# A change to a kernel

A Trainium2 kernel in Tile for eight cores. Each change is traced through the code before it is run; then its result is given, and at the end why.

## The inputs

From the reference program:

~~~python
D_MODEL = 1024
BATCH = 1
SEQ = 512
DEPTH = 2
N_MIXERS = 2
N_NSA_LAYERS = (DEPTH + 1) // 2
N_FOX_LAYERS = DEPTH // 2
HEAD_DIM = 64
N_HEADS = D_MODEL // HEAD_DIM
HQ = N_HEADS * HEAD_DIM
NSA_GROUPS = 4
NSA_REP = N_HEADS // NSA_GROUPS
NSA_KV = NSA_GROUPS * HEAD_DIM
CMP_LEN = 32
CMP_STRIDE = 16
SEL_LEN = 64
N_SEL = 16
WINDOW = 512
PHI_HIDDEN = 256
Q_CHUNK = 64
N_BRANCH = 3
NSA_PROJ = HQ + 6 * NSA_KV + N_BRANCH * N_HEADS
FORCE_SCORE = 1e4
FOX_BLOCK = 128
FOX_PROJ = 3 * HQ + N_HEADS
D_FF = 2816
CONV_WIDTH = 3
ROPE_THETA = 10000.0
ALPHA = (2 * DEPTH) ** 0.25
BETA = (8 * DEPTH) ** -0.25
LN_EPS = 1e-5
kernel_name = "nsa_fox_interleaved_deepnorm_convffn"
_drawn_inputs = setup_float32
def setup_float32(seed: int = 0) -> dict:
    key = jax.random.key(0)
    ks = jax.random.split(key, 24)
    nrm = jax.random.normal
    f32 = jnp.float32
    NA, NF = N_NSA_LAYERS, N_FOX_LAYERS
    return {
        "x": nrm(ks[0], (BATCH, SEQ, D_MODEL), f32),
        "nsa_w_in": nrm(ks[1], (NA, D_MODEL, NSA_PROJ), f32) * D_MODEL ** -0.5,
        "nsa_b_gate": nrm(ks[2], (NA, N_BRANCH * N_HEADS), f32) * 0.1,
        "nsa_pe": nrm(ks[3], (NA, CMP_LEN, HEAD_DIM), f32) * 0.1,
        "nsa_phik_w1": nrm(ks[4], (NA, CMP_LEN * HEAD_DIM, PHI_HIDDEN), f32) * (CMP_LEN * HEAD_DIM) ** -0.5,
        "nsa_phik_b1": nrm(ks[5], (NA, PHI_HIDDEN), f32) * 0.02,
        "nsa_phik_w2": nrm(ks[6], (NA, PHI_HIDDEN, HEAD_DIM), f32) * PHI_HIDDEN ** -0.5,
        "nsa_phiv_w1": nrm(ks[7], (NA, CMP_LEN * HEAD_DIM, PHI_HIDDEN), f32) * (CMP_LEN * HEAD_DIM) ** -0.5,
        "nsa_phiv_b1": nrm(ks[8], (NA, PHI_HIDDEN), f32) * 0.02,
        "nsa_phiv_w2": nrm(ks[9], (NA, PHI_HIDDEN, HEAD_DIM), f32) * PHI_HIDDEN ** -0.5,
        "nsa_w_o": nrm(ks[10], (NA, HQ, D_MODEL), f32) * HQ ** -0.5 * BETA,
        "fox_w_in": nrm(ks[11], (NF, D_MODEL, FOX_PROJ), f32) * D_MODEL ** -0.5,
        "fox_b_f": jax.random.uniform(ks[12], (NF, N_HEADS), f32, 1.0, 5.0),
        "fox_w_o": nrm(ks[13], (NF, HQ, D_MODEL), f32) * HQ ** -0.5 * BETA,
        "ffn_w_up": nrm(ks[14], (DEPTH, D_MODEL, 2 * D_FF), f32) * D_MODEL ** -0.5,
        "ffn_conv_w": nrm(ks[15], (DEPTH, CONV_WIDTH, 2 * D_FF), f32) * CONV_WIDTH ** -0.5,
        "ffn_conv_b": nrm(ks[16], (DEPTH, 2 * D_FF), f32) * 0.02,
        "ffn_w_down": nrm(ks[17], (DEPTH, D_FF, D_MODEL), f32) * D_FF ** -0.5 * BETA,
        "ln1_g": 1.0 + nrm(ks[18], (DEPTH, D_MODEL), f32) * 0.02,
        "ln1_b": nrm(ks[19], (DEPTH, D_MODEL), f32) * 0.02,
        "ln2_g": 1.0 + nrm(ks[20], (DEPTH, D_MODEL), f32) * 0.02,
        "ln2_b": nrm(ks[21], (DEPTH, D_MODEL), f32) * 0.02,
    }
def setup_float32(seed=0):
    import zlib
    import numpy as np
    out = dict(_drawn_inputs(seed))
    spreads = {}
    factors = {'nsa_b_gate': 8.0,
     'nsa_pe': 5.609,
     'nsa_phik_w1': 2.995,
     'nsa_phik_b1': 58.251,
     'nsa_phik_w2': 2.926,
     'nsa_phiv_b1': 8.0,
     'ffn_conv_b': 6.115}
    for name, (base, spread) in spreads.items():
        noise = np.random.default_rng([zlib.crc32(name.encode()), seed]).standard_normal(out[name].shape)
        drawn = base * np.exp(spread * noise) if base else spread * noise
        out[name] = __import__('jax').numpy.asarray(drawn.astype(out[name].dtype))
    for name, factor in factors.items():
        out[name] = (out[name] * factor).astype(out[name].dtype)
    return out
def setup_inputs():
    return {k: jnp.asarray(v).astype(jnp.bfloat16) for k, v in setup_float32(0).items()}
~~~

## The kernel

This version passes the check below.

~~~python
import numpy as np
import ml_dtypes
import concourse.bass as bass
from concourse import mybir
BF = mybir.dt.bfloat16
F32 = mybir.dt.float32
I32 = mybir.dt.int32
ACT = mybir.ActivationFunctionType
ALU = mybir.AluOpType
AX = mybir.AxisListType.X
GROUPS = [list(range(8))]
ALPHA = 4.0 ** 0.25
NEG = -1.0e30
PARTS = [(0, 256), (256, 256)]
DEPTH = 3
def input_shard_spec():
    return {}
def _consts():
    q = np.arange(128)
    ident = np.eye(128, dtype=np.float32)
    mask = np.where(q[None, :] > q[:, None], NEG, 0.0).astype(np.float32)
    rot = np.zeros((128, 128), np.float32)
    for m in range(128):
        if m % 64 < 32:
            rot[m + 32, m] = -1.0
        else:
            rot[m - 32, m] = 1.0
    inv = 10000.0 ** (-np.arange(0, 64, 2, dtype=np.float64) / 64)
    ang = np.arange(512)[None, :] * np.tile(inv, 4)[:, None]
    cm = np.zeros((128, 4, 32), np.float32)
    for i in range(4):
        for b in range(32):
            cm[:, i, b] = np.where((b < 31) & (16 * b + 31 <= 128 * i + q), 0.0, NEG)
    triu = np.where(q[None, :] >= q[:, None], 1.0, 0.0).astype(np.float32)
    parts = [ident, mask, rot, np.cos(ang), np.sin(ang), cm.reshape(128, 128), triu]
    return np.concatenate(parts, axis=1).astype(ml_dtypes.bfloat16)
def kernel(tc, ins, outs):
    nc = tc.nc
    S, G, SY = nc.scalar, nc.gpsimd, nc.sync
    class Vector:
        held = False
        def __getattr__(self, name):
            def call(*a, **k):
                r = getattr(nc.vector, name)(*a, **k)
                return tc.keep_in_program_order(r) if self.held else r
            return call
    V = Vector()
    class T:
        @staticmethod
        def matmul(*a, **k):
            return tc.keep_in_program_order(nc.tensor.matmul(*a, **k))
        @staticmethod
        def transpose(*a, **k):
            return tc.keep_in_program_order(nc.tensor.transpose(*a, **k))
    out = outs[0][0]
    pid = nc.partition_id()
    grp = pid // 2
    cdram = nc.inline_tensor(_consts(), name="consts")
    W = [n // 8 for _, n in PARTS]
    with tc.sbuf_pool(name="c", bufs=1) as cp, tc.sbuf_pool(name="wk", bufs=2) as wk, \
            tc.psum_pool(name="big", bufs=5) as pbig, tc.psum_pool(name="acc", bufs=1) as pacc, \
            tc.psum_pool(name="sm", bufs=2) as psm:
        def t1(shape, dt, name, tag=None):
            return cp.tile(shape, dt, name=name, tag=tag or name)
        hist, paced = [], []
        gate_ = []
        def load(o, i):
            d = SY.dma_start(out=o, in_=i)
            if paced and len(hist) >= DEPTH:
                tc.add_manual_dep(d.ins, hist[-DEPTH].ins.name,
                                  mybir.DependencyInfo(mybir.DependencyClass.Sync, mybir.DependencyReason.DATA), reason="pace loads")
            if gate_:
                tc.add_manual_dep(d.ins, gate_.pop().ins.name,
                                  mybir.DependencyInfo(mybir.DependencyClass.Sync, mybir.DependencyReason.DATA), reason="late loads")
            hist.append(d)
        still = t1([128, 512], BF, "still")
        V.memset(still[:], 0.0)
        def warm(n, pool=pacc, tag="a"):
            ps = pool.tile([128, 512], F32, tag=tag, name="warm")
            for k in range(n):
                T.matmul(ps[:], still[:, 0:128], still[:], start=True, stop=True)
        xn = t1([128, 4, 1024], BF, "xn", "B")
        cst = t1([128, 1664], BF, "cst")
        SY.dma_start(out=cst[:, 0:128], in_=cdram[:, 0:128])
        for i in range(4):
            SY.dma_start(out=xn[:, i, :], in_=ins["x"][0, 128 * i:128 * i + 128, :])
        ident = cst[:, 0:128]
        mask = cst[:, 128:256]
        rot = cst[:, 256:384]
        cos = cst[:, 384:896]
        sin = cst[:, 896:1408]
        cmask = cst[:, 1408:1536].rearrange("p (i b) -> p i b", i=4)
        triu_b = cst[:, 1536:1664]
        win = ins["nsa_w_in"][0].rearrange("(k p) n -> p k n", p=128)
        wq = t1([128, 8, 128], BF, "wq")
        wk2 = t1([128, 8, 128], BF, "wk2")
        wv = t1([128, 8, 134], BF, "wv")
        wc = t1([128, 8, 128], BF, "wc")
        load(wc[:, :, 0:64], win[:, :, bass.ds(grp * 64 + 1024, 64)])
        load(wc[:, :, 64:128], win[:, :, bass.ds(grp * 64 + 1280, 64)])
        SY.dma_start(out=wq[:], in_=win[:, :, bass.ds(pid * 128, 128)])
        load(wk2[:, :, 0:64], win[:, :, bass.ds(grp * 64 + 1536, 64)])
        load(wk2[:, :, 64:128], win[:, :, bass.ds(grp * 64 + 2048, 64)])
        load(cst[:, 128:1664], cdram[:, 128:1664])
        w1 = t1([128, 32, 256], BF, "w1", "A")
        for hv, nm in ((0, "nsa_phik_w1"), (64, "nsa_phiv_w1")):
            for lo in (0, 16):
                load(w1[hv:hv + 64, lo:lo + 16], ins[nm][0].rearrange("(l d) h -> d l h", d=64)[:, lo:lo + 16])
            if hv == 0:
                load(wv[:, :, 0:64], win[:, :, bass.ds(grp * 64 + 1792, 64)])
                load(wv[:, :, 64:128], win[:, :, bass.ds(grp * 64 + 2304, 64)])
                load(wv[:, :, 128:134], win[:, :, bass.ds(pid * 6 + 2560, 6)])
        pe2 = t1([32, 128], BF, "pe2")
        for j in range(2):
            G.dma_start(out=pe2[:, 64 * j:64 * j + 64], in_=ins["nsa_pe"][0])
        rows = t1([68, 128], BF, "rows")
        G.dma_start(out=rows[64:66, :], in_=ins["nsa_phik_b1"][0].rearrange("(c p) -> c p", p=128))
        G.dma_start(out=rows[66:68, :], in_=ins["nsa_phiv_b1"][0].rearrange("(c p) -> c p", p=128))
        for n, nm in enumerate(["ln1_g", "ln1_b", "ln2_g", "ln2_b"]):
            G.dma_start(out=rows[16 * n:16 * n + 16, :], in_=ins[nm].rearrange("l (m p) -> (l m) p", p=128))
        w2k = t1([128, 2, 128], BF, "w2k")
        w2v = t1([128, 2, 64], BF, "w2v")
        for j in range(2):
            G.dma_start(out=w2k[:, :, 64 * j:64 * j + 64], in_=ins["nsa_phik_w2"][0].rearrange("(c p) d -> p c d", p=128))
        G.dma_start(out=w2v[:], in_=ins["nsa_phiv_w2"][0].rearrange("(c p) d -> p c d", p=128))
        bg = t1([1, 8], BF, "bg")
        G.dma_start(out=bg[:, 0:6], in_=ins["nsa_b_gate"][0:1, bass.ds(pid * 6, 6)])
        cvr = t1([16, 352], BF, "cvr")
        for hf in range(2):
            G.dma_start(out=cvr[8 * hf:8 * hf + 6, :],
                        in_=ins["ffn_conv_w"][:, :, bass.ds(pid * 352 + 2816 * hf, 352)].rearrange("l t n -> (l t) n"))
            G.dma_start(out=cvr[8 * hf + 6:8 * hf + 8, :], in_=ins["ffn_conv_b"][:, bass.ds(pid * 352 + 2816 * hf, 352)])
        G.dma_start(out=bg[:, 6:8], in_=ins["fox_b_f"][0:1, bass.ds(pid * 2, 2)])
        wo = [t1([128, 8, 1024], BF, "wo0"), None]
        wup = [t1([128, 8, 2, 352], BF, f"wup{l}") for l in range(2)]
        wdn = [t1([128, 3, 1024], BF, f"wdn{l}") for l in range(2)]
        fin = ins["fox_w_in"][0].rearrange("(k p) n -> p k n", p=128)
        fq = t1([128, 8, 128], BF, "fq")
        fk = t1([128, 8, 128], BF, "fk")
        fv = t1([128, 8, 130], BF, "fv")
        def load_wo(l):
            src = (ins["nsa_w_o"] if l == 0 else ins["fox_w_o"])[0].rearrange("(k p) n -> p k n", p=128)
            if l == 1:
                wo[1] = t1([128, 8, 1024], BF, "wo1", "A")
            for q in range(8):
                load(wo[l][:, q], src[:, q])
        def load_up(l):
            src = ins["ffn_w_up"][l].rearrange("(k p) n -> p k n", p=128)
            for q in range(2):
                for hf in range(2):
                    load(wup[l][:, 4 * q:4 * q + 4, hf, :], src[:, 4 * q:4 * q + 4, bass.ds(pid * 352 + 2816 * hf, 352)])
        def load_dn(l):
            src = ins["ffn_w_down"][l]
            for c in range(3):
                kk = 128 if c < 2 else 96
                load(wdn[l][0:kk, c, :], src[bass.ds(pid * 352 + 128 * c, kk), :])
        paced.append(True)
        load_wo(0)
        load_up(0)
        load_dn(0)
        def load_fox():
            load(fq[:], fin[:, :, bass.ds(pid * 128, 128)])
            load(fk[:], fin[:, :, bass.ds(pid * 128 + 1024, 128)])
            load(fv[:, :, 0:128], fin[:, :, bass.ds(pid * 128 + 2048, 128)])
            load(fv[:, :, 128:130], fin[:, :, bass.ds(pid * 2 + 3072, 2)])
        late = {"out1": load_fox, "up0": lambda: load_wo(1), "up1": lambda: (load_up(1), load_dn(1))}
        def when(what, d):
            if what in late:
                gate_.append(d)
                late.pop(what)()
        avg = t1([128, 128], BF, "avg")
        V.memset(avg[:], 1.0 / 1024)
        onesr = t1([1, 128], BF, "onesr")
        V.memset(onesr[:], 1.0)
        onesb = t1([128, 128], BF, "onesb")
        V.memset(onesb[:], 1.0)
        xT = t1([128, 8, 512], BF, "xT", "D")
        warm(6)
        for i in range(4):
            if i:
                warm(1)
            for hh in range(2):
                px = pbig.tile([128, 4, 128], BF, tag="b", name="px")
                for m in range(4):
                    T.transpose(px[:, m, :], xn[:, i, 128 * (4 * hh + m):128 * (4 * hh + m) + 128], ident)
                eng = V.tensor_copy if hh == 0 else S.copy
                eng(xT[:, 4 * hh:4 * hh + 4, 128 * i:128 * i + 128], px[:])
        par = t1([128, 68], F32, "par")
        peT = t1([128, 32], F32, "peT")
        cv = t1([128, 3, 16], F32, "cv")
        def par_prep():
            pt = psm.tile([128, 512], BF, tag="s", name="pt")
            T.transpose(pt[:, 0:68], rows[:, :], ident[0:68, 0:68])
            V.tensor_copy(par[:], pt[:, 0:68])
            for k in (0, 32):
                V.tensor_scalar(par[:, k:k + 16], par[:, k:k + 16], 0.375, None, ALU.mult)
        def pe_prep():
            pt2 = psm.tile([128, 512], BF, tag="s", name="pt2")
            T.transpose(pt2[:, 0:32], pe2[:, :], ident[0:32, 0:32])
            V.tensor_copy(peT[:], pt2[:, 0:32])
        def cv_prep():
            pt3 = psm.tile([128, 3, 16], BF, tag="s", name="pt3")
            for c in range(3):
                kk = 128 if c < 2 else 96
                T.transpose(pt3[0:kk, c, :], cvr[:, 128 * c:128 * c + kk], ident[0:16, 0:16])
            V.tensor_copy(cv[:, 0:2], pt3[:, 0:2])
            V.tensor_copy(cv[0:96, 2], pt3[0:96, 2])
        def lnp(n, l):
            return par[:, 16 * n + 8 * l:16 * n + 8 * l + 8]
        junk = t1([128, 2], F32, "junk")
        def preload(func, after):
            S.activation(junk[0:after.shape[0], 0:1], after, func)
        def exchange(pieces, stream, **pat):
            with tc.collective(replica_groups=GROUPS, shared_outs=[d for _, _, d in pieces], sems=len(pieces), stream=stream) as cc:
                incs = [cc.remote_dma_broadcast_einops(dst, src, remote_sem=sem, **pat) for (dst, src, _), sem in zip(pieces, cc.sems)]
                for (_, _, shared), sem, n in zip(pieces, cc.sems, incs):
                    cc.wait_inc(sem, n, acquire=[shared])
        HS = [slice(0, 64), slice(64, 128)]
        def row_max(qT, kd, i, negm):
            n = 128 * (i + 1)
            ps = [pbig.tile([128, 512], F32, tag="b", name="ps1") for _ in range(2)]
            for h in range(2):
                T.matmul(ps[h][:, 0:n], qT[HS[h], 128 * i:128 * i + 128], kd[HS[h], 0:n], start=True, stop=False)
            for h in range(2):
                T.matmul(ps[h][:, 128 * i:n], ident, mask, start=False, stop=True)
                V.tensor_reduce(negm[:, h:h + 1], ps[h][:, 0:n], AX, ALU.max, negate=True)
        def exps(qT, kd, i, negm):
            n = 128 * (i + 1)
            ps = [pbig.tile([128, 512], F32, tag="b", name="ps2") for _ in range(2)]
            for h in range(2):
                T.matmul(ps[h][:, 0:n].rearrange("p (j q) -> p j q", q=128), negm[:, h:h + 1].broadcast_to([128, 128]),
                         ident.unsqueeze(1).broadcast_to([128, i + 1, 128]), start=True, stop=False)
            for j in range(i + 1):
                for h in range(2):
                    T.matmul(ps[h][:, 128 * j:128 * j + 128], kd[HS[h], 128 * j:128 * j + 128],
                             qT[HS[h], 128 * i:128 * i + 128], start=False, stop=False)
            pp = []
            for h in range(2):
                T.matmul(ps[h][:, 128 * i:n], mask, ident, start=False, stop=True)
                e = wk.tile([128, 512], BF, tag="pp", name="pp", bufs=8)
                S.activation(e[:, 0:n], ps[h][:, 0:n], ACT.Exp, scale=0.125)
                pp.append(e)
            return pp
        def put_o(oT, oc, i):
            p, (t0, n) = next((k, pn) for k, pn in enumerate(PARTS) if pn[0] <= 128 * i < pn[0] + pn[1])
            pot = psm.tile([128, 128], BF, tag="s", name="pot")
            d = T.transpose(pot[:], oc[:].rearrange("p h d -> p (h d)"), ident)
            when(f"out{i}", d)
            S.copy(oT[p][:].rearrange("p s t -> p (s t)")[:, 128 * i - t0:128 * i - t0 + 128], pot[:])
        def ln_sum(ps, res, w):
            z = wk.tile([128, 8, w], F32, tag="z", name="z")
            V.scalar_tensor_tensor(z[:], res, ALPHA, ps, ALU.mult, ALU.add)
            zz = wk.tile([128, 8, 2, w], BF, tag="zz", name="zz")
            S.activation(zz[:, :, 1, :], z[:], ACT.Square)
            V.tensor_copy(zz[:, :, 0, :], z[:])
            return z, zz
        def ln_stat(zs, w):
            st = psm.tile([128, 2, w], F32, tag="s", name="st")
            for m in range(8):
                T.matmul(st[:], avg[:], zs[1][:, m], start=m == 0, stop=m == 7)
            return zs[0], st
        def ln(zs, g, b, w, name, want_f32=True, between=(), pool=False):
            others = iter(between)
            def other():
                for f in others:
                    f()
                    break
            z, st = zs
            sm = wk.tile([128, 5, w], F32, tag="sm", name="sm")
            mu, v, y, yy, t = (sm[:, k] for k in range(5))
            V.tensor_copy(mu, st[:, 0])
            V.tensor_tensor(v, mu, mu, ALU.mult)
            V.scalar_tensor_tensor(v, st[:, 1], 1e-5, v, ALU.add, ALU.subtract)
            (G if pool else V).tensor_tensor(z[:], z[:], mu.unsqueeze(1).broadcast_to([128, 8, w]), ALU.subtract)
            V.tensor_scalar(y.bitcast(I32), v.bitcast(I32), -0.5, 1597463007.0, ALU.mult, ALU.add)
            other()
            V.tensor_tensor(yy, y, y, ALU.mult)
            other()
            V.tensor_tensor(t, yy, v, ALU.mult)
            other()
            (G if pool else V).tensor_tensor(z[:], z[:], g.unsqueeze(2).broadcast_to([128, 8, w]), ALU.mult)
            V.scalar_tensor_tensor(t, t, -10.0 / 3.0, t, ALU.add, ALU.mult)
            other()
            V.scalar_tensor_tensor(y, t, 5.0, y, ALU.add, ALU.mult)
            hh = [slice(0, 4), slice(4, 8)]
            for h in hh:
                V.tensor_tensor(z[:, h], z[:, h], y.unsqueeze(1).broadcast_to([128, 4, w]), ALU.mult)
            xo = t1([128, 8, w], F32, "xo_" + name)
            xb = wk.tile([128, 8, w], BF, tag="xb", name="xb")
            for h in hh:
                d = V.tensor_tensor(xb[:, h], z[:, h], b[:, h].unsqueeze(2).broadcast_to([128, 4, w]), ALU.add)
            def keep():
                k = G.tensor_tensor(xo[:], z[:], b.unsqueeze(2).broadcast_to([128, 8, w]), ALU.add)
                tc.add_manual_dep(k.ins, d.ins.name, mybir.DependencyInfo(mybir.DependencyClass.Sync, mybir.DependencyReason.DATA),
                                  reason="the exchange first")
            return xo, (xb, keep if want_f32 else None)
        def wo_sum(l, p, rv, res):
            ps = pacc.tile([128, 8, W[p]], F32, tag="a", name="psy")
            for m in range(8):
                for r in range(8):
                    d = T.matmul(ps[:, m, :], wo[l][:, r, 128 * m:128 * m + 128], rv[:, r, :], start=r == 0, stop=r == 7)
            return ln_sum(ps[:], res, W[p])
        def gather(p, xb, ev, prev):
            t0, n = PARTS[p]
            xb, keep = xb
            if prev is not None:
                for hh in range(2):
                    S.copy(ev[hh][:, :, 0:2], prev[hh][:, :, -2:])
            exchange([(ev[hh][:, :, 2:2 + n].rearrange("p m (r t) -> p m r t", r=8), xb[:, 4 * hh:4 * hh + 4], ev[hh][:, :, 2:2 + n])
                      for hh in range(2)], f"s{p}", repeat="R p m t -> S p m R t")
            keep()
        def up_conv(l, p, c, ev, mid=None):
            t0, n = PARTS[p]
            kk = 128 if c < 2 else 96
            hs = []
            for hf in range(2):
                ps = pbig.tile([128, 512], F32, tag="b", name="psu")
                for m in range(8):
                    d = T.matmul(ps[0:kk, 0:n + 2], wup[l][:, m, hf, 128 * c:128 * c + kk], ev[m // 4][:, m % 4, 0:n + 2], start=m == 0, stop=m == 7)
                when(f"up{p}", d)
                w = cv[0:kk, c, hf * 8 + l * 3:hf * 8 + l * 3 + 3]
                bb = cv[0:kk, c, hf * 8 + 6 + l:hf * 8 + 7 + l]
                two = hf == 0 or p == 0
                a = wk.tile([128, n], BF if two else F32, tag=f"ha{hf}{p * hf}", name="ha")
                S.activation(a[0:kk], ps[0:kk, 2:n + 2], ACT.Identity, bias=bb, scale=w[:, 2:3])
                if two:
                    a1 = wk.tile([128, n], BF, tag="ha2", name="ha2")
                    S.activation(a1[0:kk], ps[0:kk, 1:n + 1], ACT.Copy, scale=w[:, 1:2])
                    V.tensor_tensor(a[0:kk], a[0:kk], a1[0:kk], ALU.add)
                else:
                    V.scalar_tensor_tensor(a[0:kk], ps[0:kk, 1:n + 1], w[:, 1:2], a[0:kk], ALU.mult, ALU.add)
                hb = wk.tile([128, n], BF, tag=f"hb{hf}", name="hb", bufs=4)
                V.scalar_tensor_tensor(hb[0:kk], ps[0:kk, 0:n], w[:, 0:1], a[0:kk], ALU.mult, ALU.add)
                hs.append(hb)
                if hf == 0 and mid is not None:
                    mid()
            return hs
        def up_act(p, c, hs):
            n = PARTS[p][1]
            kk = 128 if c < 2 else 96
            ga = wk.tile([128, n], BF, tag="ga", name="ga")
            S.activation(ga[0:kk], hs[0][0:kk], ACT.Gelu_apprx_tanh)
            gg = wk.tile([128, n], BF, tag="gg", name="gg", bufs=6)
            V.tensor_tensor(gg[0:kk], ga[0:kk], hs[1][0:kk], ALU.mult)
            return gg
        def up(l, p, c, ev, mid=None):
            return up_act(p, c, up_conv(l, p, c, ev, mid))
        def down(l, p, gg, fill=0):
            t0, n = PARTS[p]
            w = W[p]
            ps = [pbig.tile([128, 2, n], F32, tag="b", name="psd") for _ in range(4)]
            for q in range(4):
                if fill and q == 3:
                    warm(fill)
                for c in range(2):
                    for mm in range(2):
                        m = 2 * q + mm
                        d = T.matmul(ps[q][:, mm, :], wdn[l][:, c, 128 * m:128 * m + 128], gg[c][:], start=c == 0 and mm == 0, stop=False)
            for m in range(8):
                T.matmul(ps[m // 2][:, m % 2, :], wdn[l][0:96, 2, 128 * m:128 * m + 128], gg[2][0:96], start=False, stop=m % 2 == 1)
            pieces = []
            for q in range(4):
                yp = wk.tile([128, 8, 2, w], BF, tag=f"yp{p}{q}", name="yp", bufs=1)
                (S.copy if q % 2 == 0 else V.tensor_copy)(
                    yp[:].rearrange("p s m t -> p m s t"), ps[q][:].rearrange("p m (s t) -> p m s t", s=8))
                rv = wk.tile([128, 8, 2, w], BF, tag=f"yr{p}{q}", name="yr", bufs=1)
                pieces.append((rv[:].rearrange("p r m t -> p r (m t)"), yp[:].rearrange("p s m t -> p s (m t)"), rv[:]))
            exchange(pieces, f"s{p}", rearrange="R p S t -> S p R t")
            return [d for _, _, d in pieces]
        def down_sum(p, rv, res):
            ps = pacc.tile([128, 8, W[p]], F32, tag="a", name="pss")
            for q in range(4):
                for r in range(8):
                    T.matmul(ps[:, 2 * q:2 * q + 2], ident, rv[q][:, r], start=q == 0 and r == 0, stop=q == 3 and r == 7)
            return ln_sum(ps[:], res, W[p])
        def proj(w, name):
            ps = pbig.tile([128, 512], F32, tag="b", name=name)
            for m in range(8):
                T.matmul(ps[:], w[:, m, :], xT[:, m], start=m == 0, stop=m == 7)
            return ps
        qT = t1([128, 512], BF, "qT")
        qr = t1([128, 512], BF, "qr")
        kT = t1([128, 512], BF, "kT")
        ks2 = t1([128, 512], BF, "ks2")
        kw2 = t1([128, 512], BF, "kw2")
        def rope(src):
            pr = pbig.tile([128, 512], F32, tag="b", name="pr")
            T.matmul(pr[:], rot, src[:], start=True, stop=True)
            a = wk.tile([128, 512], BF, tag="ra", name="ra")
            V.tensor_tensor(a[:], src[:], cos, ALU.mult)
            c = wk.tile([128, 512], BF, tag="rc", name="rc")
            V.tensor_tensor(c[:], pr[:], sin, ALU.mult)
            return a, c
        kcT = t1([128, 512], BF, "kcT")
        S.copy(kcT[:], proj(wc, "pc")[:])
        pe_prep()
        blk = t1([128, 32, 31], BF, "blk")
        kv = kcT[:].rearrange("p (b l) -> p l b", l=16)
        for l1 in range(2):
            V.tensor_tensor(blk[:, 16 * l1:16 * l1 + 16, :], kv[:, :, l1:l1 + 31],
                            peT[:, 16 * l1:16 * l1 + 16].unsqueeze(2).broadcast_to([128, 16, 31]), ALU.add)
        S.copy(qT[:], proj(wq, "pq")[:])
        S.copy(kT[:], proj(wk2, "pk")[:])
        a, c = rope(qT)
        V.tensor_tensor(qr[:], a[:], c[:], ALU.add)
        par_prep()
        a, c = rope(kT)
        for lo in (0, 64):
            V.tensor_tensor(ks2[lo:lo + 64], a[0:64], c[0:64], ALU.add)
            V.tensor_tensor(kw2[lo:lo + 64], a[64:128], c[64:128], ALU.add)
        vv = t1([128, 4, 2, 65], BF, "vv")
        gate = t1([128, 4, 6], F32, "gate")
        V.memset(vv[:, :, :, 64:65], 1.0)
        def vproj(i):
            pv = psm.tile([128, 134], F32, tag="s", name="pv")
            for m in range(8):
                T.matmul(pv[:], xT[:, m, 128 * i:128 * i + 128], wv[:, m, :], start=m == 0, stop=False)
            T.matmul(pv[:, 128:134], onesr[:], bg[:, 0:6], start=False, stop=True)
            S.copy(vv[:, i, :, 0:64], pv[:, 0:128].rearrange("p (b d) -> p b d", b=2))
            S.activation(gate[:, i, :], pv[:, 128:134], ACT.Tanh, scale=0.5)
            V.tensor_scalar(gate[:, i], gate[:, i], 0.5, 0.5, ALU.mult, ALU.add)
        xres = []
        for p, (t0, n) in enumerate(PARTS):
            xres.append(t1([128, 8, W[p]], F32, f"xres{p}"))
            V.tensor_copy(xres[p][:], xT[:, :, bass.ds(pid * W[p] + t0, W[p])])
        ocm = t1([128, 4, 2, 64], F32, "ocm")
        hT = t1([128, 2, 2, 32], F32, "hT")
        u = t1([128, 2, 2, 32], F32, "u")
        hg = t1([128, 2, 2, 2, 32], BF, "hg")
        V.memset(hT[:, :, :, 31:32], 0.0)
        kcm = t1([128, 32], BF, "kcm")
        vcm = t1([64, 2, 64], BF, "vcm")
        V.memset(vcm[:], 0.0)
        sc = t1([128, 2, 4, 32], F32, "sc")
        cmx = t1([128, 2, 4], F32, "cmx")
        pcx = t1([128, 4, 2, 32], BF, "pcx")
        pcT = t1([64, 4, 128], BF, "pcT")
        def cmp_hidden(kvi):
            ph = pacc.tile([128, 2, 32], F32, tag="a", name="ph")
            rs = slice(64 * kvi, 64 * kvi + 64)
            for l in range(32):
                for hc in range(2):
                    T.matmul(ph[:, hc, 0:31], w1[rs, l, 128 * hc:128 * hc + 128], blk[rs, l, :],
                             start=l == 0 and hc == 0, stop=l == 31 and hc == 1)
            h, v = hT[:, kvi], u[:, kvi]
            V.tensor_tensor(h[:, :, 0:31], ph[:, :, 0:31],
                            par[:, 64 + 2 * kvi:66 + 2 * kvi].unsqueeze(2).broadcast_to([128, 2, 31]), ALU.add)
            V.tensor_tensor(v, h, h, ALU.mult)
            V.tensor_scalar(v, v, 0.044715, 1.0, ALU.mult, ALU.add)
            V.tensor_tensor(v, v, h, ALU.mult)
            S.activation(v, v, ACT.Tanh, scale=0.7978845608028654)
            V.tensor_scalar(h, h, 0.5, None, ALU.mult)
            for j in range(2 if kvi else 1):
                V.scalar_tensor_tensor(hg[:, kvi, :, j, :], v, 1.0, h, ALU.add, ALU.mult)
        def cmp_k():
            pkc = pacc.tile([128, 32], F32, tag="a", name="pkc")
            for hc in range(2):
                T.matmul(pkc[:], w2k[:, hc, :], hg[:, 0, hc, 0, :], start=hc == 0, stop=hc == 1)
            V.tensor_copy(kcm[:], pkc[:])
        def cmp_v():
            pvc = psm.tile([64, 64], F32, tag="s", name="pvc")
            for hc in range(2):
                T.matmul(pvc[:], hg[:, 1, hc].rearrange("p a b -> p (a b)"), w2v[:, hc, :], start=hc == 0, stop=hc == 1)
            for h in range(2):
                S.copy(vcm[32 * h:32 * h + 32, h, :], pvc[32 * h:32 * h + 32, :])
        def cmp_score():
            for h in range(2):
                pcs = psm.tile([128, 4, 32], F32, tag="s", name="pcs")
                for i in range(4):
                    T.matmul(pcs[:, i, :], qT[64 * h:64 * h + 64, 128 * i:128 * i + 128], kcm[64 * h:64 * h + 64, :], start=True, stop=True)
                V.tensor_tensor(sc[:, h], pcs[:], cmask, ALU.add)
            V.tensor_reduce(cmx[:], sc[:], AX, ALU.max)
            V.tensor_scalar(cmx[:], cmx[:], -1.0e20, None, ALU.max)
            V.tensor_tensor(sc[:], sc[:], cmx[:].unsqueeze(3).broadcast_to([128, 2, 4, 32]), ALU.subtract)
            S.activation(sc[:], sc[:], ACT.Exp, scale=0.125)
            V.tensor_reduce(cmx[:], sc[:], AX, ALU.add)
            V.tensor_scalar(cmx[:], cmx[:], 1e-30, None, ALU.max)
            V.reciprocal(cmx[:], cmx[:])
        def cmp_weights():
            V.tensor_tensor(cmx[:], cmx[:], gate[:].rearrange("p i (h b) -> p h i b", h=2)[:, :, :, 0], ALU.mult)
            V.tensor_tensor(pcx[:].rearrange("p i h b -> p h i b"), sc[:], cmx[:].unsqueeze(3).broadcast_to([128, 2, 4, 32]), ALU.mult)
            ppc = pacc.tile([64, 4, 128], BF, tag="a", name="ppc")
            for i in range(4):
                T.transpose(ppc[:, i, :], pcx[:, i].rearrange("p h b -> p (h b)"), ident)
            S.copy(pcT[:], ppc[:])
        def cmp_out():
            poc = pacc.tile([128, 4, 2, 64], F32, tag="a", name="poc")
            for i in range(4):
                T.matmul(poc[:, i], pcT[:, i, :], vcm[:], start=True, stop=True)
            S.copy(ocm[:], poc[:])
        negm = t1([128, 4, 2, 2], BF, "negm")
        def nsa_pv(i, pps):
            po = psm.tile([128, 2, 2, 65], F32, tag="s", name="po")
            for b in range(2):
                for h in range(2):
                    for j in range(i + 1):
                        T.matmul(po[:, h, b, :], pps[b][h][:, 128 * j:128 * j + 128], vv[:, j, b, :], start=j == 0, stop=j == i)
            cf = wk.tile([128, 2, 2], F32, tag="cf", name="cf")
            V.reciprocal(cf[:], po[:, :, :, 64])
            V.tensor_tensor(cf[:], cf[:], gate[:, i, :].rearrange("p (h b) -> p h b", h=2)[:, :, 1:3], ALU.mult)
            ow = wk.tile([128, 2, 2, 64], F32, tag="ow", name="ow")
            V.tensor_tensor(ow[:], po[:, :, :, 0:64], cf[:].unsqueeze(3).broadcast_to([128, 2, 2, 64]), ALU.mult)
            ob = wk.tile([128, 2, 64], F32, tag="ob", name="ob", bufs=4)
            V.tensor_tensor(ob[:], ow[:, :, 0], ow[:, :, 1], ALU.add)
            return ob
        def nsa_out(i, oT, ob):
            oc = wk.tile([128, 2, 64], BF, tag="oc", name="oc")
            V.tensor_tensor(oc[:], ob[:], ocm[:, i], ALU.add)
            put_o(oT, oc, i)
        fst = {}
        def fox_start():
            fst["lf"] = t1([128, 4, 2, 2], BF, "lf")
            fst["vf"] = t1([128, 4, 2, 65], BF, "vf")
            V.memset(fst["vf"][:, :, :, 64:65], 1.0)
            fst["ncum"] = t1([128, 4, 2], F32, "ncum")
            fst["qF"] = [t1([128, 512], BF, f"qF{h}") for h in range(2)]
            fst["kF"] = [t1([128, 512], BF, f"kF{h}") for h in range(2)]
            for h in range(2):
                G.memset(fst["qF"][h][64:128, :], 0.0)
                G.memset(fst["kF"][h][64:128, :], 0.0)
                G.memset(fst["qF"][h][96:98, :], 1.0)
                G.memset(fst["kF"][h][64:65, :], 1.0)
            fst["negf"] = t1([128, 4, 2, 32], BF, "negf")
            G.memset(fst["negf"][:], 0.0)
            fst["nhl"] = t1([128, 4, 2, 32], BF, "nhl")
            G.memset(fst["nhl"][:], 0.0)
        def fox_gate(p, ev):
            t0, n = PARTS[p]
            i0, i1 = t0 // 128, (t0 + n) // 128
            lf = fst["lf"]
            k = i1 - i0
            pz = psm.tile([128, k, 2], F32, tag="s", name="pz")
            for i in range(k):
                for m in range(8):
                    first = T.matmul(pz[:, i, :], ev[m // 4][:, m % 4, 2 + 128 * i:130 + 128 * i], fv[:, m, 128:130], start=m == 0, stop=False)
                T.matmul(pz[:, i, :], onesr[:], bg[:, 6:8], start=False, stop=True)
            fz = wk.tile([128, 6, k, 2], F32, tag="fz", name="fz")
            z, e, y, ey, nn, dd = (fz[:, j] for j in range(6))
            V.tensor_copy(z, pz[:])
            V.scalar_tensor_tensor(e, z, -1.0, z, ALU.mult, ALU.min)
            S.activation(e, e, ACT.Exp)
            V.scalar_tensor_tensor(y, e, -3.28, e, ALU.add, ALU.mult)
            V.tensor_scalar(y, y, -0.3035, None, ALU.mult)
            S.activation(ey, y, ACT.Exp)
            V.scalar_tensor_tensor(nn, e, 1.0, ey, ALU.add, ALU.subtract)
            V.scalar_tensor_tensor(dd, e, 1.0, ey, ALU.add, ALU.add)
            V.reciprocal(dd, dd)
            V.scalar_tensor_tensor(nn, nn, 2.0, dd, ALU.mult, ALU.mult)
            V.scalar_tensor_tensor(y, z, 0.0, y, ALU.min, ALU.subtract)
            V.tensor_tensor(lf[:, i0:i1, :, 0], nn, y, ALU.subtract)
            V.tensor_tensor(nn, nn, y, ALU.subtract)
            V.tensor_tensor(lf[:, i0:i1, :, 1], nn, lf[:, i0:i1, :, 0], ALU.subtract)
        def fox_qk(p, ev, which):
            t0, n = PARTS[p]
            for w, dst, nm in (((fk, fst["kF"], "pkf"), (fq, fst["qF"], "pqf"))[which],):
                ps = pbig.tile([128, 512], F32, tag="b", name=nm)
                for m in range(8):
                    T.matmul(ps[:, 0:n], w[:, m, :], ev[m // 4][:, m % 4, 2:2 + n], start=m == 0, stop=m == 7)
                for h in range(2):
                    S.copy(dst[h][0:64, t0:t0 + n], ps[64 * h:64 * h + 64, 0:n])
        def fox_cum(p):
            t0, n = PARTS[p]
            i0, i1 = t0 // 128, (t0 + n) // 128
            k = i1 - i0
            lf, ncum = fst["lf"], fst["ncum"]
            pcu = psm.tile([128, k, 2, 2], F32, tag="s", name="pcu")
            for j in range(i0, i1):
                for jj in range(j + 1):
                    T.matmul(pcu[:, j - i0], triu_b if jj == j else onesb[:], lf[:, jj], start=jj == 0, stop=jj == j)
            V.tensor_reduce(ncum[:, i0:i1], pcu[:], AX, ALU.add)
            nhl = fst["nhl"]
            V.tensor_scalar(nhl[:, i0:i1, :, 0], ncum[:, i0:i1], 8.0, None, ALU.mult)
            V.scalar_tensor_tensor(nhl[:, i0:i1, :, 1], ncum[:, i0:i1], 8.0, nhl[:, i0:i1, :, 0], ALU.mult, ALU.subtract)
        def fox_bias(p):
            t0, n = PARTS[p]
            i0, k = t0 // 128, n // 128
            nhl = fst["nhl"]
            pnt = psm.tile([64, 512], BF, tag="s", name="pnt")
            for j in range(k):
                T.transpose(pnt[:, 128 * j:128 * j + 128], nhl[:, i0 + j].rearrange("p h s -> p (h s)"), ident)
            for h in range(2):
                S.copy(fst["kF"][h][96:98, t0:t0 + n], pnt[32 * h:32 * h + 2, 0:n])
        def fox_v(p, i, ev):
            pv = psm.tile([128, 128], F32, tag="s", name="pvf")
            lo = 2 + 128 * i - PARTS[p][0]
            for m in range(8):
                T.matmul(pv[:], ev[m // 4][:, m % 4, lo:lo + 128], fv[:, m, 0:128], start=m == 0, stop=m == 7)
            S.copy(fst["vf"][:, i, :, 0:64], pv[:].rearrange("p (b d) -> p b d", b=2))
        def fox_max(i, heads=(0, 1)):
            n = 128 * (i + 1)
            qF, kF, negf = fst["qF"], fst["kF"], fst["negf"]
            for h in heads:
                ps = pbig.tile([128, 512], F32, tag="b", name="ps1")
                T.matmul(ps[:, 0:n], qF[h][:, 128 * i:128 * i + 128], kF[h][:, 0:n], start=True, stop=False)
                d = T.matmul(ps[:, 128 * i:n], ident, mask, start=False, stop=True)
                V.tensor_reduce(negf[:, i, h, 0:1], ps[:, 0:n], AX, ALU.max, negate=True)
        def fox_neg(i):
            qF, negf = fst["qF"], fst["negf"]
            pm = psm.tile([64, 128], BF, tag="s", name="pm")
            T.transpose(pm[:], negf[:, i].rearrange("p h s -> p (h s)"), ident)
            for h in range(2):
                S.copy(qF[h][64:65, 128 * i:128 * i + 128], pm[32 * h:32 * h + 1, :])
        def fox_exps(i):
            n = 128 * (i + 1)
            qF, kF = fst["qF"], fst["kF"]
            pp = []
            for h in range(2):
                ps = pbig.tile([128, 512], F32, tag="b", name="ps2")
                for j in range(i + 1):
                    T.matmul(ps[:, 128 * j:128 * j + 128], kF[h][:, 128 * j:128 * j + 128],
                             qF[h][:, 128 * i:128 * i + 128], start=j == 0, stop=False)
                T.matmul(ps[:, 128 * i:n], mask, ident, start=False, stop=True)
                e = wk.tile([128, 512], BF, tag="pp", name="pp", bufs=8)
                S.activation(e[:, 0:n], ps[:, 0:n], ACT.Exp, scale=0.125)
                pp.append(e)
            return pp
        def fox_pv(i, pp):
            vf = fst["vf"]
            po = psm.tile([128, 2, 65], F32, tag="s", name="pof")
            for h in range(2):
                for j in range(i + 1):
                    T.matmul(po[:, h, :], pp[h][:, 128 * j:128 * j + 128], vf[:, j, h, :], start=j == 0, stop=j == i)
            cf = wk.tile([128, 2], F32, tag="cff", name="cff")
            V.reciprocal(cf[:], po[:, :, 64])
            oc = wk.tile([128, 2, 64], BF, tag="oc", name="ocf")
            V.tensor_tensor(oc[:], po[:, :, 0:64], cf[:].unsqueeze(2).broadcast_to([128, 2, 64]), ALU.mult)
            return oc
        def send_o(p, oT):
            rv = wk.tile([128, 8, W[p]], BF, tag=f"rv{p}", name="rv", bufs=1)
            exchange([(rv[:], oT[p][:], rv[:])], f"s{p}", rearrange="R p S t -> S p R t")
            return rv
        def evs(tag):
            return [[t1([128, 4, n + 2], BF, f"ev{tag}{p}{hh}") for hh in range(2)] for p, (t0, n) in enumerate(PARTS)]
        def new_o(l):
            return [t1([128, 8, W[p]], BF, f"oT{l}{p}", f"oT{p}") for p in range(2)]
        def store(p, xb):
            xb = xb[0]
            t0, n = PARTS[p]
            w = W[p]
            pieces = []
            fall = t1([32, 4, 8, 256], BF, f"fa{p}", ("A", "wo0")[p])
            for k in range(4):
                pf = psm.tile([32, 2, 128], BF, tag="s", name="pf")
                for m in range(2):
                    T.transpose(pf[0:w, m, :], xb[:, 2 * k + m, :], ident)
                of = wk.tile([32, 256], BF, tag=f"of{k}", name="of")
                (S.copy if k % 2 else V.tensor_copy)(of[:], pf[:].rearrange("p a d -> p (a d)"))
                fa = fall[:, k]
                pieces.append((fa, of[:], fa))
            exchange(pieces, f"s{p}", repeat="R p f -> S p R f")
            for k in range(4):
                eng = SY if k % 2 == 0 or p == 0 else S
                eng.dma_start(out=out[t0:t0 + n, 256 * k:256 * k + 256].rearrange("(r t) d -> t r d", r=8), in_=pieces[k][0])
        A, B = 0, 1
        e1, e2 = evs("a"), evs("b")
        for hh in range(2):
            G.memset(e1[A][hh][:, :, 0:2], 0.0)
        kds = [ks2, kw2]
        its = [(i, b) for i in range(4) for b in range(2)]
        pps, obs = {}, {}
        def rm(k):
            i, b = its[k]
            row_max(qr, kds[b], i, negm[:, i, b, :])
        def ex(k):
            i, b = its[k]
            pps[its[k]] = exps(qr, kds[b], i, negm[:, i, b, :])
        def pv(i):
            obs[i] = nsa_pv(i, [pps[i, 0], pps[i, 1]])
        def norm_ab(l, sA, res, out_last):
            out_last()
            rvB = send_o(B, oT)
            x1A, xbA = ln(sA, lnp(0, l), lnp(1, l), W[A], "a0")
            gather(A, xbA, e1[A], None)
            zB, sB = [], []
            gA = [up(l, A, 0, e1[A], lambda: zB.append(wo_sum(l, B, rvB, res[B])))]
            gA.append(up(l, A, 1, e1[A], lambda: sB.append(ln_stat(zB[0], W[B]))))
            x1B, xbB = ln(sB[0], lnp(0, l), lnp(1, l), W[B], "a1", pool=True)
            gather(B, xbB, e1[B], e1[A])
            return [x1A, x1B], gA
        def ffn(l, x1, gA):
            gA.append(up(l, A, 2, e1[A]))
            yA = down(l, A, gA)
            gB, zA, outA = [up(l, B, 0, e1[B])], [], []
            gB.append(up(l, B, 1, e1[B], lambda: zA.append(down_sum(A, yA, x1[A][:]))))
            def norm_a():
                outA.extend(ln(ln_stat(zA[0], W[A]), lnp(2, l), lnp(3, l), W[A], "b0", l == 0))
                if l == 0:
                    gather(A, outA[1], e2[A], None)
            if l == 0:
                norm_a()
            gB.append(up(l, B, 2, e1[B]))
            if l == 0:
                preload(ACT.Exp, gB[2][0:96, 0:1])
            if l == 1:
                norm_a()
            yB = down(l, B, gB, 0 if l else 6)
            return outA, yB
        oT = new_o(0)
        cmp_hidden(0)
        warm(2, pbig, "b")
        rm(0)
        rm(1)
        ex(0)
        warm(2, pbig, "b")
        cmp_k()
        ex(1)
        cmp_score()
        rm(2)
        vproj(0)
        vproj(1)
        cmp_hidden(1)
        rm(3)
        ex(2)
        vproj(2)
        vproj(3)
        pv(0)
        ex(3)
        rm(4)
        cmp_v()
        rm(5)
        cmp_weights()
        pv(1)
        cv_prep()
        cmp_out()
        ex(4)
        for i in range(2):
            nsa_out(i, oT, obs[i])
        rvA = send_o(A, oT)
        ex(5)
        rm(6)
        pv(2)
        res = [x[:] for x in xres]
        zA = wo_sum(0, A, rvA, res[A])
        rm(7)
        sA = ln_stat(zA, W[A])
        ex(6)
        ex(7)
        preload(ACT.Gelu_apprx_tanh, pps[3, 1][1][:, 0:1])
        pv(3)
        def out_b():
            nsa_out(2, oT, obs[2])
            warm(5)
            nsa_out(3, oT, obs[3])
            warm(3)
        x1, gA = norm_ab(0, sA, res, out_b)
        fox_start()
        (x2A, xbA), yB = ffn(0, x1, gA)
        fox_gate(A, e2[A])
        fox_qk(A, e2[A], 0)
        zB = down_sum(B, yB, x1[B][:])
        fox_qk(A, e2[A], 1)
        fox_cum(A)
        sB = ln_stat(zB, W[B])
        V.held = True
        x2B, xbB = ln(sB, lnp(2, 0), lnp(3, 0), W[B], "b1")
        V.held = False
        gather(B, xbB, e2[B], None)
        fox_v(A, 0, e2[A])
        warm(2)
        fox_bias(A)
        fox_v(A, 1, e2[A])
        fox_max(0)
        fox_max(1)
        warm(4)
        fox_neg(0)
        warm(2)
        p0 = fox_exps(0)
        fox_neg(1)
        warm(2)
        p1 = fox_exps(1)
        oT = new_o(1)
        res = [x2A[:], x2B[:]]
        o0 = fox_pv(0, p0)
        fox_gate(B, e2[B])
        o1 = fox_pv(1, p1)
        fox_qk(B, e2[B], 0)
        put_o(oT, o0, 0)
        put_o(oT, o1, 1)
        rvA = send_o(A, oT)
        fox_qk(B, e2[B], 1)
        fox_cum(B)
        fox_v(B, 2, e2[B])
        fox_bias(B)
        zA = wo_sum(1, A, rvA, res[A])
        fox_max(2)
        warm(2, pbig, "b")
        sA = ln_stat(zA, W[A])
        fox_v(B, 3, e2[B])
        x1A, xbA = ln(sA, lnp(0, 1), lnp(1, 1), W[A], "a0", between=[lambda: fox_max(3, (0,)), lambda: fox_max(3, (1,))])
        gather(A, xbA, e1[A], None)
        fox_neg(2)
        p2 = fox_exps(2)
        warm(2)
        fox_neg(3)
        warm(2)
        p3 = fox_exps(3)
        preload(ACT.Gelu_apprx_tanh, p3[1][:, 0:1])
        o2 = fox_pv(2, p2)
        o3 = fox_pv(3, p3)
        put_o(oT, o2, 2)
        warm(3)
        put_o(oT, o3, 3)
        rvB = send_o(B, oT)
        zB, sB = [], []
        gA = [up(1, A, 0, e1[A], lambda: zB.append(wo_sum(1, B, rvB, res[B])))]
        gA.append(up(1, A, 1, e1[A], lambda: sB.append(ln_stat(zB[0], W[B]))))
        x1B, xbB = ln(sB[0], lnp(0, 1), lnp(1, 1), W[B], "a1", pool=True)
        gather(B, xbB, e1[B], e1[A])
        x1 = [x1A, x1B]
        (_, xbA), yB = ffn(1, x1, gA)
        zB = down_sum(B, yB, x1[B][:])
        sB = ln_stat(zB, W[B])
        store(A, xbA)
        _, xbB = ln(sB, lnp(2, 1), lnp(3, 1), W[B], "b1", False)
        store(B, xbB)
~~~

## The check

Each version is built for the chip and then run in the instruction-level simulator with its race detector on. The run must end, and the outputs must be finite and agree with the reference within bounds. A version can fail by a data race, a semaphore race, a deadlock, NaN or inf, wrong values, a read of memory that it has not written, or a refusal by the build. The simulator fills memory that was never written with NaN and refuses most reads of bytes that still belong to an earlier tile. Tile gives a tile its slot at its first write; tiles of one tag take their slots in the order in which the code first writes them, while other ready work may be reordered; a deadlock over slots is found when the kernel is built.

## Change 1, to the kernel above

~~~diff
--- before.py
+++ after.py
@@ -259,7 +259,7 @@
             for m in range(8):
                 T.matmul(st[:], avg[:], zs[1][:, m], start=m == 0, stop=m == 7)
             return zs[0], st
-        def ln(zs, g, b, w, name, want_f32=True, between=(), pool=False):
+        def ln(zs, g, b, w, name, want_f32=True, between=(), pool=False, exact=False):
             others = iter(between)
             def other():
                 for f in others:
@@ -272,16 +272,20 @@
             V.tensor_tensor(v, mu, mu, ALU.mult)
             V.scalar_tensor_tensor(v, st[:, 1], 1e-5, v, ALU.add, ALU.subtract)
             (G if pool else V).tensor_tensor(z[:], z[:], mu.unsqueeze(1).broadcast_to([128, 8, w]), ALU.subtract)
-            V.tensor_scalar(y.bitcast(I32), v.bitcast(I32), -0.5, 1597463007.0, ALU.mult, ALU.add)
-            other()
-            V.tensor_tensor(yy, y, y, ALU.mult)
-            other()
-            V.tensor_tensor(t, yy, v, ALU.mult)
-            other()
-            (G if pool else V).tensor_tensor(z[:], z[:], g.unsqueeze(2).broadcast_to([128, 8, w]), ALU.mult)
-            V.scalar_tensor_tensor(t, t, -10.0 / 3.0, t, ALU.add, ALU.mult)
-            other()
-            V.scalar_tensor_tensor(y, t, 5.0, y, ALU.add, ALU.mult)
+            if exact:
+                G.tensor_scalar(y, v, -0.5, None, ALU.pow)
+                V.scalar_tensor_tensor(z[:], z[:], 1.0 / 0.375, g.unsqueeze(2).broadcast_to([128, 8, w]), ALU.mult, ALU.mult)
+            else:
+                V.tensor_scalar(y.bitcast(I32), v.bitcast(I32), -0.5, 1597463007.0, ALU.mult, ALU.add)
+                other()
+                V.tensor_tensor(yy, y, y, ALU.mult)
+                other()
+                V.tensor_tensor(t, yy, v, ALU.mult)
+                other()
+                (G if pool else V).tensor_tensor(z[:], z[:], g.unsqueeze(2).broadcast_to([128, 8, w]), ALU.mult)
+                V.scalar_tensor_tensor(t, t, -10.0 / 3.0, t, ALU.add, ALU.mult)
+                other()
+                V.scalar_tensor_tensor(y, t, 5.0, y, ALU.add, ALU.mult)
             hh = [slice(0, 4), slice(4, 8)]
             for h in hh:
                 V.tensor_tensor(z[:, h], z[:, h], y.unsqueeze(1).broadcast_to([128, 4, w]), ALU.mult)
@@ -811,5 +815,5 @@
         zB = down_sum(B, yB, x1[B][:])
         sB = ln_stat(zB, W[B])
         store(A, xbA)
-        _, xbB = ln(sB, lnp(2, 1), lnp(3, 1), W[B], "b1", False)
+        _, xbB = ln(sB, lnp(2, 1), lnp(3, 1), W[B], "b1", False, exact=True)
         store(B, xbB)
~~~

### Trace

1. Hunks in order.
 - `ln` gains a parameter `exact=False`; no buffer.
 - The middle of `ln` is put under `if exact: ... else: ...`. The `else` arm holds the old lines. The new arm has a GpSimd `tensor_scalar` with `ALU.pow` from `v` to `y`, and a VectorE `scalar_tensor_tensor` on `z` with 1/0.375 and `g`. It touches tiles `sm` and `z` and constant tile `par`.
 - The last `ln` call, name "b1" in layer 1, passes `exact=True`.
 No PSUM tile, tag, exchange or semaphore is named.

2. Who reaches the new arm? The positional arguments are `sB, lnp(2, 1), lnp(3, 1), W[B], "b1", False`, so `want_f32=False`, `between=()`, `pool=False`, then `exact=True`. With w = 256 // 8 = 32, z is [128, 8, 32] F32 and sm is [128, 5, 32] F32. Every other call takes the default, whose lines are the old ones in the old order. The skipped `other()` calls belong to an empty iterator here, so no fox_max is lost; the call that passes two lambdas is the layer-1 "a0" call.

3. Does the scale still come out right? In the old arm, with y0 the bit guess and t = y0²·v, the lines give t(t − 10/3), then (t(t − 10/3) + 5)·y0. The third-order step for the inverse root is y0·(15/8 − 10/8·t + 3/8·t²) = 0.375·y0·(5 − 10/3·t + t²). So old y is rsqrt(v)/0.375, and the missing 0.375 must be in g.
 `par_prep` has `for k in (0, 32): V.tensor_scalar(par[:, k:k + 16], par[:, k:k + 16], 0.375, ...)`. Columns 0..15 are ln1_g and 32..47 are ln2_g.
 `lnp(2, 1)` is columns 16·2 + 8 = 40..47, which are inside 32..47. The new arm computes z·(1/0.375)·(0.375·gain), which is z·gain, and then multiplies by y = v^(−0.5). The factors cancel exactly as required. Bias `lnp(3, 1)`, columns 56..63, is unscaled and is still added afterwards.

4. Could `v` be zero or negative, making pow return NaN or inf? `V.scalar_tensor_tensor(v, st[:, 1], 1e-5, v, ALU.add, ALU.subtract)` gives (E[z²] + 1e-5) − mu². Here z is ALPHA·x1 plus the FFN output, and x1 is a normalised vector of gain near 1, with ALPHA = 4^0.25 = 1.414. The variance is therefore of order 2 with a mean near zero, and bf16 rounding of the squares shifts it by well under a percent. The base is positive on every token. The same v fed a bit trick before, which also needs a positive float. No NaN source remains.

5. Is the pow operand layout right? `G.tensor_scalar(y, v, -0.5, None, ALU.pow)` has out, in, scalar1, scalar2, op0, matching `V.tensor_scalar(par..., 0.375, None, ALU.mult)`. The value is v to the power −0.5, elementwise over [128, 32]. Reversing the operands would need a reverse flag, and none is given. For v = 2 it yields 0.707.

6. May GpSimd run it? Both operands are slices of `sm`, allocated from `wk`, an SBUF pool; the PSUM statistics `st` are read only by VectorE lines into mu and v. The Trainium skill, on the PSUM page, bars GpSimd from PSUM, and this instruction has no such operand. Both sides are F32, so no cast to a low-precision type arises. The Trainium skill does not list which ALU operators GpSimd implements, so a builder refusal of pow there is a residual uncertainty with no printed line to prove it.

7. Is the VectorE instruction legal? In order: out z, in0 z, scalar 2.6667, in1 g broadcast to [128, 8, 32], op0 mult, op1 mult. The broadcast has steps 1 and 0 over 8 and 32, the same view the old `tensor_tensor` consumed. Two free dims on a `scalar_tensor_tensor` already occur in `cmp_hidden`'s hg write, a strided one. Both inputs are SBUF tensors starting at partition 0, so their quadrants agree and the hang rule of the VectorE page does not apply. In-place z reads and writes the same element positions.

8. What orders y between two engines? The chain is: VectorE writes v; GpSimd reads v and writes y; VectorE reads y in the two half multiplies `z[:, h] * y`. These are accesses through the tile `sm`, and Tile records the read-after-write pairs and creates the semaphores. No `tile_critical` surrounds them. GpSimd does not touch z in this call, since `pool=False` puts the mean subtraction on VectorE, so z is a VectorE-only chain from there to xb.
 Could Pool core skew matter? Core k reads partitions 16k..16k+15 of v, written by VectorE, and writes the same partitions of y. No other core's output is consumed.

9. Does anything read bytes not written? In the new arm slices yy and t (sm indices 3 and 4) are never written. Their readers are all in the `else` arm. mu, v and y are each written before use. xo is a `t1` tile whose sole writer is `keep`; with want_f32 False it is not run, and `store` uses `xb[0]` only. That is as before for this call.

10. Can a cycle form on the GpSimd queue? The pow sits after `store(A, xbA)` in program order. Its needs are v, hence sB, hence zB, hence yB from the earlier `down` exchange. Were it held behind the A store's collective work, that work needs xbA on every core, which comes from norm_a before `down(l, B)`; nothing in the A store reads what the pow writes. The following `store(B, xbB)` waits on xb, in the forward direction only. Slots: sm rotates over 2 with its last reader a VectorE multiply, as before, all finite.
 Earlier GpSimd work, the "a1" norm's `pool=True` subtract and multiply and its `keep`, precedes all this and feeds x1B, which `down_sum` needs anyway.

11. Weighing. Accuracy moves toward the exact inverse root, the 0.375 cancels, and old calls are untouched. The riskiest new access is y, written by GpSimd and read by VectorE, closed by Tile's tracking of `sm`. The only open point is acceptance of pow on GpSimd, on which no printed line speaks against it. A clean run is the forecast, with a build refusal as the next possibility.

Verdict before the run: it passes the check (chance of passing: 83 in 100).

### Result

The version was refused by the build.

~~~text
AssertionError: tensor_scalar on nc.gpsimd: op0=pow and op1=bypass must each be one of bypass, add, subtract, mult, max, min, is_equal, is_gt, is_ge, is_le, is_lt, the Pool engine's TENSOR_SCALAR op set (neuron-cc: NCC_IXCG966 "Instruction engine check failed (Pool)"; a bit-vector op pair is a Vector-engine-only form there, NCC_IBIR766). not_equal and the bit-vector ops run on nc.vector.tensor_scalar; divide, pow, mod and abs_max on neither engine's tensor_scalar
~~~

## Trying a fix

The message refuses a `tensor_scalar` on `nc.gpsimd` whose `op0` is `pow`; `op1=bypass` comes from the line having no second operator. The only such line is the one the change added, `G.tensor_scalar(y, v, -0.5, None, ALU.pow)`, reached once through `exact=True`. Step 6 left this refusal open and step 11 weighed it as unlikely. Moving the line to `V` cannot help, since the message says that `pow` runs on neither engine's `tensor_scalar`. A repair has to put v^(-0.5) into `y` by other instructions, unscaled, because the next line already cancels the 0.375 in `g`. A VectorE reciprocal of `v` followed by a ScalarE `Sqrt` does so; the Trainium skill's ScalarE page gives that pair in place of `Rsqrt`. No other printed line uses `ALU.pow`.

~~~diff
--- before.py
+++ after.py
@@ -274,5 +274,6 @@
             (G if pool else V).tensor_tensor(z[:], z[:], mu.unsqueeze(1).broadcast_to([128, 8, w]), ALU.subtract)
             if exact:
-                G.tensor_scalar(y, v, -0.5, None, ALU.pow)
+                V.reciprocal(y, v)
+                S.activation(y, y, ACT.Sqrt)
                 V.scalar_tensor_tensor(z[:], z[:], 1.0 / 0.375, g.unsqueeze(2).broadcast_to([128, 8, w]), ALU.mult, ALU.mult)
             else:
~~~

`pow` is gone. `V.reciprocal` and in-place `S.activation` on F32 slices already occur in `fox_gate`. With `v` near 2, `y` becomes sqrt(1/v), near 0.7, and 1/v, near 0.5, is a positive and ordinary input for `Sqrt`. Tile orders VectorE, ScalarE and VectorE through `sm`, and no tile is added. New is only the `Sqrt` function and its table set; its error is far below bf16 rounding. A second refusal hidden behind the first, in the `scalar_tensor_tensor` with a broadcast, is a small risk. Chance of passing: 93 in 100.

The patched version passed the check.

The pass confirms that the refusal is gone and that reciprocal followed by `Sqrt` meets the check's bounds; the patched version was not run on a chip. This cures the fault, keeps the inverse root without the bit guess, and gives up its placement on GpSimd. The forecast's "its error is far below bf16 rounding" is not shown: the Trainium skill's measured 58 ULP covers inputs in [1,2), and 1/v lies near 0.5.

## Why change 1 failed

The deciding rule is that an engine's `tensor_scalar` takes only its own set of ALU operators, and the build refuses any other. The rule comes from the build's message. Before the change every `tensor_scalar` stood on `V` with mult, add or max, and the root came from the bit guess and multiply-add lines.

On a chip. The build refuses this version, so no program exists and nothing reaches a chip.

The trace in hindsight. Step 6 went wrong. It looked at the right instruction and asked "May GpSimd run it?", but settled only memory space and dtype and left operator support open; step 11 kept a clean run as the forecast. Step 5 took the operand layout from a VectorE `ALU.mult` line, which says nothing of `pow`, so its sentence that the value is v to the power -0.5 describes a call that the build does not accept. The kernel as printed gave a warning: the other compute calls on `G` are memsets or a `tensor_tensor` with add, subtract or mult, `tensor_scalar` is otherwise always on `V`, and the kernel before the change has no `pow`. That was a reason for doubt, not a proof: the operator set became known with the message. Step 3, on the 0.375 in `g`, holds, and the patched version relies on it.

To carry over. When a change gives an engine a `tensor_scalar` with an ALU operator not yet used there, check that the engine takes that operator: for GpSimd, against the Pool operator set in the message; for VectorE too, `divide`, `pow`, `mod` and `abs_max` are out. Legal memory and dtype do not settle it.
